# One transformer layer: two attention branches, gated mixing and squared-ReLU feed-forward

A Trainium2 kernel in Tile, and a series of changes to it. Each change is traced through the code, then its result is given.

The kernel streams 60 weight chunks from DRAM, all but the first through three rotating `raw` slots; ScalarE copies each chunk into an F32R tile `hi`, VectorE subtracts to form `lo`, and `mm3` builds a product from three matmuls. `run_slot` issues a chunk's matmuls in order and calls the events registered with `at` at fractions of that list, so loads, splits and evacuations are written between matmuls. In the last loop the chunks in `SEVEN` use seven block products instead of eight, with weight combinations that GpSimd DMAs build in the DRAM tiles `VD` and `v_load` brings into `VS["a"]` or `gx`. The products accumulate in PSUM, and `seven_sum`, `final_a` and `final_b` add the residual and apply the final row norm. Semaphores between engines and DMAs come from the tracked accesses of each tile, and a pool slot passes to a new tile only when the old one's accesses are done.

## The inputs

The reference program's inputs, by name, type and shape:

~~~text
x: float32 [1, 256, 1024]
norm1_g: float32 [1, 1024]
w_in: float32 [1, 1024, 4888]
cmp_pe_k: float32 [1, 32, 64]
cmp_pe_v: float32 [1, 32, 64]
cmp_k_w1: float32 [1, 2048, 64]
cmp_k_w2: float32 [1, 64, 64]
cmp_v_w1: float32 [1, 2048, 64]
cmp_v_w2: float32 [1, 64, 64]
w_up_nsa: float32 [1, 512, 1024]
w_up_moba: float32 [1, 512, 1024]
w_out: float32 [1, 1024, 1024]
norm2_g: float32 [1, 1024]
w_ff1: float32 [1, 1024, 4096]
w_ff2: float32 [1, 4096, 1024]
norm_f_g: float32 [1024]
~~~

## The kernel

This version passes the check below. Parts that the changes do not touch are left out, as marked.

~~~python
from contextlib import ExitStack
import concourse.bass as bass
import concourse.tile as tile
from concourse import mybir
from concourse._compat import with_exitstack
from concourse.masks import make_identity
F32 = mybir.dt.float32
F32R = mybir.dt.float32r
AF = mybir.ActivationFunctionType
ALU = mybir.AluOpType
AX = mybir.AxisListType.X
NEG = -3.0e38
EPS = 1e-6
NCMP = 15
CHUNKS = (
    [(s, i, n) for i in range(2) for s, n in (("kva", 1536), ("kvb", 1632))]
    + [(s, i, 2048) for s in ("q", "qm", "km", "vm") for i in range(2)]
    + [("gm", i, 2048) for i in range(8)]
    + [("upn", i, 2048) for i in range(2)]
    + [("upm", i, 2048) for i in range(2)]
    + [("wout", i, 2048) for i in range(4)]
    + [("ff1", i, 2048) for i in range(16)]
    + [("ff2", i, 2048) for i in range(16)]
)
NCH = len(CHUNKS)
SEVEN = tuple(range(1, 12))
FOUR = (4, 6, 8, 10)
C_Q, C_QM, C_KM, C_VM, C_GM, C_UPN, C_UPM, C_WOUT, C_FF1, C_FF2 = (
    4, 6, 8, 10, 12, 20, 22, 24, 28, 44)
K_MASK, K_COS, K_SIN, K_CMP, K_BDK, K_BDV, K_IND, K_N = 0, 128, 160, 192, 222, 254, 382, 386
S_PE, S_W2, S_N = 0, 32, 288
@with_exitstack
def hybrid_layer(ctx: ExitStack, tc: tile.TileContext, firstd, gxd, w, w1c, small, const, gf, out):
    nc = tc.nc
    act, dve, pool, pe = nc.scalar, nc.vector, nc.gpsimd, nc.tensor
    PS = bass.MemoryType.PSUM
    wp = ctx.enter_context(tc.tile_pool(name="wp", bufs=3))
    dp = ctx.enter_context(tc.tile_pool(name="dp", bufs=1, space=bass.MemoryType.DRAM))
    cp = ctx.enter_context(tc.tile_pool(name="cp", bufs=1))
    ps = ctx.enter_context(tc.tile_pool(name="ps", bufs=1, space=PS))
    at_stack = ExitStack()
    ap_ = at_stack.enter_context(tc.tile_pool(name="att", bufs=1))
    early_stack = ExitStack()
    ps_e = early_stack.enter_context(tc.tile_pool(name="ps_e", bufs=1, space=PS))
    ctx.enter_context(tc.manual_schedule())
    def bank(tag, name):
        return ps.tile([128, 512], F32, name=name, tag=tag)
    turn = {"acc": ["acc0", "acc1"], "tp": ["tp", "yb"]}
    def next_bank(kind):
        t = turn[kind]
        t.append(t.pop(0))
        return bank(t[-1], kind)
    def acc_tile():
        return next_bank("acc")
    def tp_tile():
        return next_bank("tp")
    pools = {}
    def s_tile(x):
        if "s" not in pools:
            early_stack.close()
            pools["s"] = at_stack.enter_context(tc.tile_pool(name="ps_s", bufs=1, space=PS))
        return pools["s"].tile([128, 2, 512], F32, name="S" + "ab"[x])
    raw, hi, lo = {}, {}, {}
    def seven(c):
        return c >= C_FF2 and c - C_FF2 in SEVEN
    def raw_tile(c):
        raw[c] = wp.tile([128, 2048], F32, name="raw")
    def load_part(c, i, parts, m=1):
        sec, j, n = CHUNKS[c]
        n = 1536 if seven(c) else n
        a, b = i * n // parts, (i + m) * n // parts
        nc.sync.dma_start(raw[c][:, a:b], w[sec][j - (sec == "kva"), :, a:b])
    def load(c):
        if c < NCH:
            raw_tile(c)
            n = 2 if c >= NCH - 2 or c == C_FF2 else 1
            for i in range(n):
                load_part(c, i, n)
    def split(c, part, parts=2, which=""):
        if c >= NCH:
            return
        n = CHUNKS[c][2]
        if part == 0 and c not in hi:
            hi[c] = wp.tile([128, 2048], F32R, name="whi")
            lo[c] = wp.tile([128, 2048], F32R, name="wlo")
        a, b = part * n // parts, (part + 1) * n // parts
        if seven(c):
            a, b = 0, 1536
            if part:
                return
        v = raw[c][:, a:b] if c else raw0[:, part]
        if which != "l":
            act.activation(hi[c][:, a:b], v, AF.Copy)
        if which != "h":
            dve.tensor_tensor(lo[c][:, a:b], v, hi[c][:, a:b].bitcast(F32),
                              op=ALU.subtract)
    zero = nc.const_aps.tensor(0.0, [128, 128], F32)
    warm = bank("yb", "yb")
    for _ in range(7):
        pe.matmul(warm[:, 0:128], zero, zero, start=True, stop=True, skip_group_check=True)
    VD, VS = {}, {}
    def v_blocks(i):
        return (w["ff2"][i].rearrange("p (a n) -> p a n", a=4),
                VD[i].rearrange("p (a n) -> p a n", n=512))
    def v_copy(i):
        VD[i] = dp.tile([128, 2048 if i in FOUR else 1536], F32, name=f"vd{i}")
        b, v = v_blocks(i)
        pool.dma_start(v[:, 0:2], b[:, 0:3:2, :])
        pool.dma_start(v[:, 2], b[:, 2, :])
    def v_add(i):
        b, v = v_blocks(i)
        pool.dma_start(v[:, 0:3], b[:, 3:4, :].to_broadcast([128, 3, 512]), accum_op=ALU.add)
        pool.dma_start(v[:, 2], b[:, 0, :], accum_op=ALU.add)
    def v_fourth(i):
        b, v = v_blocks(i)
        pool.dma_start(v[:, 3], v[:, 2])
        pool.dma_start(v[:, 3], b[:, 1, :], accum_op=ALU.add)
    def v_tile(i):
        if i not in VS:
            if "a" not in VS:
                VS["a"] = FB["p"].tile([128, 2048], F32, name="vv")
            VS[i] = gx[:, 16:] if SEVEN.index(i) % 2 else VS["a"]
        return VS[i]
    def v_load(i, a):
        s = slice(1024 * a, 1024 + (1024 if i in FOUR else 512) * a)
        nc.sync.dma_start(v_tile(i)[:, s], VD[i][:, s])
    ident = cp.tile([128, 128], F32, name="ident")
    make_identity(nc, ident)
    mhalf = cp.tile([128, 4], F32, name="mhalf")
    pool.memset(mhalf, -0.5)
    ones = cp.tile([128, 2], F32, name="ones")
    pool.memset(ones, 1.0)
    act.activation(mhalf[:, 2:4], mhalf[:, 0:2], AF.Exp)
    sm = ap_.tile([128, S_N], F32, name="sm")
    kc_ = ap_.tile([128, K_N], F32, name="kc")
    cp.tile([128, 40], F32, name="gap1")
    glr = ap_.tile([64, 2, 4, 32], F32, name="glr")
    kE = ap_.tile([128, 2, 16, 32], F32, name="kE")
    pcs = ap_.tile([128, 2, 4, 32], F32, name="pcs")
# ... lines 140 to 142 left out
    w1 = ap_.tile([128, 2, 16, 64], F32, name="w1", tag="w1")
    xsq = ap_.tile([128, 8, 256], F32, name="xsq", tag="early")
    gx = cp.tile([128, 16 + 2048], F32, name="gx")
    xT = gx[:, 16:].rearrange("p (k q) -> p k q", k=8)
    g0x = ap_.tile([128, 64 + 4 * 640], F32, name="g0x")
    x0, raw0 = (g0x[:, 16:16 + 2560].rearrange("p (k c) -> p k c", k=4)[:, :, a:b]
                for a, b in ((0, 256), (256, 640)))
    def load_x(c0, c1):
        nc.sync.dma_start(gx[:, c0:c1], gxd[:, c0:c1])
    def load_first(k):
        c0, c1 = (16 + 640 * k if k else 0), 16 + 640 * k + 640
        nc.sync.dma_start(g0x[:, c0:c1], firstd[:, c0:c1])
    raw_tile(1)
    for k in range(4):
        load_first(k)
        load_part(1, k, 4)
    raw_tile(2)
    for i in range(2):
        o = 16 + 1024 + 512 * i
        load_x(o, o + 512)
        load_part(2, i, 2)
    load(3)
    load(4)
    g1, g2 = g0x[:, 0:8], gx[:, 8:16]
    pe_sb = sm[:, S_PE:S_PE + 32].rearrange("p (s l) -> p s l", s=2)
    w2 = sm[0:64, S_W2:S_W2 + 256].rearrange("p (s c) -> p s c", s=2)
# ... lines 169 to 172 left out
    cp.tile([128, 104], F32, name="gap0")
    def act_pair(name, o):
        return (cp.tile([128, 2048 + e], F32R, name=name + n, tag="act" + n.upper())[:, o:o + 2048]
                .rearrange("p (k q) -> p k q", k=8) for n, e in (("h", 128), ("l", 16)))
    hTh, hTl = act_pair("hT", 16)
    def h_part(kt):
        x = x0[:, kt, :] if kt < 4 else xT[:, kt, :]
        if kt > 1:
            act.activation(hTh[:, kt, :], x, AF.Copy, scale=g1[:, kt:kt + 1])
        else:
            dve.tensor_scalar(hTh[:, kt, :], x, g1[:, kt:kt + 1], None, op0=ALU.mult)
        dve.scalar_tensor_tensor(hTl[:, kt, :], x, g1[:, kt:kt + 1],
                                 hTh[:, kt, :].bitcast(F32), op0=ALU.mult, op1=ALU.subtract)
    stat = cp.tile([128, 8], F32, name="stat")
    rstd = cp.tile([128, 2], F32, name="rstd")
    hrstd = stat[:, 4:6]
    def row_squares(i):
        a = slice(4 * i, 4 * i + 4)
        act.activation(xsq[:, a], xT[:, a] if i else x0, AF.Square)
    def row_sums(a, b, n):
        dve.tensor_tensor(xsq[:, a:a + n], xsq[:, a:a + n], xsq[:, b:b + n], op=ALU.add)
    def row_norm():
        tp = tp_tile()
        for t in range(2):
            mm(tp[:, 2 * t:2 * t + 2], xsq[:, 0, t * 128:(t + 1) * 128], ones, True, True)
        dve.tensor_scalar(stat[:, 0:2], tp[:, 0:4:2], 1.0 / 1024, EPS, op0=ALU.mult, op1=ALU.add)
        pool.tensor_tensor(rstd, stat[:, 0:2], mhalf[:, 0:2], op=ALU.pow)
        pool.tensor_scalar(hrstd, rstd, 0.5, None, op0=ALU.mult)
    ev = []
    def at(pos, f, *a):
        ev.append((pos, f, a))
    def run_slot(mms):
        n = len(mms)
        es = sorted(ev, key=lambda e: e[0])
        ev.clear()
        j = 0
        for i, m in enumerate(mms):
            while j < len(es) and es[j][0] <= i / n:
                es[j][1](*es[j][2])
                j += 1
            m()
        while j < len(es):
            es[j][1](*es[j][2])
            j += 1
    def mm(o, l, r, start, stop):
        pe.matmul(o, l, r, start=start, stop=stop, skip_group_check=True)
    def mm3(o, lh, ll, rh, rl, first, last, rl_last=False):
        if rl_last:
            return [lambda: mm(o, lh, rh, first, False),
                    lambda: mm(o, ll, rh, False, False),
                    lambda: mm(o, lh, rl, False, last)]
        return [lambda: mm(o, lh, rh, first, False),
                lambda: mm(o, lh, rl, False, False),
                lambda: mm(o, ll, rh, False, last)]
    def xstat(c, n, accs, kts):
# ... lines 228 to 230 left out
        if c < 3:
            order.sort(key=lambda e: e[1])
        if c < 2 or c == 3:
            for i, (x, y) in enumerate((((hTh, h), (hTl, h), (hTh, l)) * 4)):
                for t in range(2):
                    k = i // 3
                    r.append(lambda a=accs[t][:, :n], x=x[:, kts[k], t * 128:(t + 1) * 128],
                             y=y[:, k * n:(k + 1) * n], i=i: mm(a, x, y, i == 0 and c < 2, i == 11 and c == 3))
            return r
        for t, k in order:
# ... lines 241 to 246 left out
    def wstat(o, c, off, nk, ncol, ah, al, ks=None, first=0, last=None):
        r = []
        last = nk - 1 if last is None else last
        for k in (range(nk) if ks is None else ks):
            a = k * ncol + off
            r += mm3(o, hi[c][:, a:a + 128], lo[c][:, a:a + 128], ah[:, k, :], al[:, k, :],
                     k == first, k == last)
        return r
    def split_events(c, hs, ls):
        for i in range(2):
            at(hs[i], split, c + 2, i, 2, "h")
        for i in range(2):
            if ls[i] <= 1:
                at(ls[i], split, c + 2, i, 2, "l")
        if ls[1] <= 1 and not seven(c + 2) and not seven(c + 1):
            at(max(ls) + 0.05, load, c + 5)
    def std_events(c):
        if c == 9:
            split_events(c, (0.0, 0.06), (0.09, 0.46))
        elif c == 11:
            split_events(c, (0.0, 0.1005), (0.1008, 0.1015))
        elif 9 < c < 22 and c % 2:
            split_events(c, (0.0, 0.1005), (0.09, 0.1015))
        elif 9 <= c < 20:
            split_events(c, (0.0, 0.45), (0.3, 0.8))
        else:
            split_events(c, (0.0, 0.45), (0.3, 0.46))
    kva = ap_.tile([128, 2, 128], F32, name="kva", tag="kva")
    kcd = ap_.tile([128, 2, 4, 2, 64], F32, name="kcd")
    kvb = ap_.tile([128, 2, 408], F32, name="kvb")
    vm = ap_.tile([128, 2, 512], F32, name="vm")
    tm = {"kva": kva, "kvb": kvb, "vm": vm}
    def evac_tm(sec, t, acc, n):
        if sec == "kcd":
            act.activation(kcd[:, t], acc[:, 0:256].rearrange("p (a d) -> p a d", a=4)[:, :, None, :]
                           .to_broadcast([128, 4, 2, 64]), AF.Copy, scale=rstd[:, t:t + 1])
            return
        if sec == "kva":
            acc = acc[:, 256:384]
        act.activation(tm[sec][:, t, :], acc[:, :n], AF.Copy, scale=rstd[:, t:t + 1])
    def rope(z, nh):
        v = z.rearrange("p t (h d) -> p t h d", d=64)
        b = lambda a: a[:, :, None, :].to_broadcast([128, 2, nh, a.shape[-1]])
        ta = ap_.tile([128, 8, 16], F32, name="ropa")[:, :nh, :]
        tb = ap_.tile([128, 8, 16], F32, name="ropb")[:, :nh, :]
        for t in range(2):
            bb = lambda a: a[:, t, None, :].to_broadcast([128, nh, a.shape[-1]])
            dve.tensor_tensor(ta, v[:, t, :, 0:16], bb(cos), op=ALU.mult)
            dve.tensor_tensor(tb[:, :, 0:8], v[:, t, :, 8:16], bb(sin[:, :, 0:8]), op=ALU.mult)
            dve.tensor_tensor(tb[:, :, 8:16], v[:, t, :, 0:8], bb(sin[:, :, 8:16]), op=ALU.mult)
            dve.tensor_tensor(v[:, t, :, 0:16], ta, tb, op=ALU.add)
    def early_bank(t):
        return ps_e.tile([128, 512], F32, name=f"kvbacc{t}")
# ... lines 300 to 311 left out
    def split_evac(v, dst, q):
        first, h, l = dst
        w = v[:, :, 128:256] if q else v
        act.activation(h, w, AF.Copy)
        act.activation(first, v[:, :, 0:128], AF.Copy)
        dve.tensor_tensor(l, w, h.bitcast(F32), op=ALU.subtract)
    def qk_tiles(name, n, q):
        m = 128 if q else 256
        return (ap_.tile([128, n, 128], F32, name=name + "0"),
                ap_.tile([128, n, m], F32R, name=name + "h"),
                ap_.tile([128, n, m], F32R, name=name + "l"))
    def transp_k(src, dst, early=None):
        tp = tp_tile() if early is None else early_bank(early)
        for t in range(2):
            pe.transpose(tp[:, t * 128:(t + 1) * 128], src[:, t, :], ident)
        split_evac(tp[:, None, 0:256], dst, False)
    hid = ap_.tile([128, 64], F32, name="hid")
    bdk = ap_.tile([128, 32], F32, name="bdk")
    bdv = ap_.tile([128, 4, 128], F32, name="bdv")
    pcT = ap_.tile([128, 256], F32, name="pcT")
    gl = ap_.tile([64, 3, 64], F32, name="gl")
    gates = (ap_.tile([128, 56], F32, name="gates")[:, 0:48]
             .rearrange("p (b q t h) -> p b q t h", b=3, q=4, t=2))
    U = {}
# ... lines 336 to 351 left out
    def cmp_mlp1():
        tp = tp_tile()
        for l in range(16):
            for s in range(2):
                g = 32 * (2 * (l % 2) + s)
                mm(tp[g:g + 32, 0:64], kE[:, s, l, :], w1[:, s, l, :], l < 2, l >= 14)
        act.activation(hid, tp[:, 0:64], AF.Copy)
    def cmp_gelu():
        tp = tp_tile()
        for i in range(2):
            mm(tp[0:64, 0:64], hid, ident[:, 64 * i:64 * i + 64], i == 0, i == 1)
        act.activation(gl[:, 0], tp[0:64, 0:64], AF.Copy)
        dve.tensor_tensor(gl[:, 1], gl[:, 0], gl[:, 0], op=ALU.mult)
        dve.tensor_scalar(gl[:, 1], gl[:, 1], 0.044715, 1.0, op0=ALU.mult, op1=ALU.add)
        dve.tensor_tensor(gl[:, 1], gl[:, 1], gl[:, 0], op=ALU.mult)
        act.activation(gl[:, 2], gl[:, 1], AF.Tanh, scale=0.7978845608028654)
    def cmp_gelu_end():
        for s in range(2):
            a, b = (gl[:, i, None, 32 * s:32 * s + 30].to_broadcast([64, 4, 30]) for i in (2, 0))
            dve.scalar_tensor_tensor(glr[:, s, :, 0:30], a, 1.0, b, op0=ALU.add, op1=ALU.mult)
    def cmp_mlp2():
        tk = tp_tile()
        mm(tk[:, 0:32], w2[:, 0, :], glr[:, 0, 0, :], True, True)
        dve.tensor_tensor(bdk, tk[:, 0:32], kc_[:, K_BDK:K_BDK + 32], op=ALU.mult)
        tv = tp_tile()
        mm(tv[:, 0:128], glr[:, 1].rearrange("k p c -> k (p c)"), w2[:, 1, :], True, True)
        for p in range(4):
            dve.scalar_tensor_tensor(bdv[:, p, :], tv[:, 0:128], kc_[:, K_IND + p:K_IND + p + 1],
                                     kc_[:, K_BDV:K_BDV + 128], op0=ALU.mult, op1=ALU.mult)
    def gate_evac():
        for t in range(2):
            g = kvb[:, t, 384:408].rearrange("p (b q h) -> p b q h", b=3, q=4)
            act.activation(gates[:, :, :, t, :], g, AF.Tanh, scale=0.5)
        f = gates.rearrange("p b q t h -> p (b q t h)")
        dve.tensor_scalar(f, f, 1.0, 0.5, op0=ALU.add, op1=ALU.mult)
    qT = ap_.tile([128, 4, 256], F32, name="qT")
    qrT, qmT, kmT = (qk_tiles(n, 4, n != "km") for n in ("qr", "qm", "km"))
    ksT, kwT = (qk_tiles(n, 1, False) for n in ("ks", "kw"))
    st4 = ap_.tile([128, 128], F32, name="st4")[:, 0:64].rearrange("p (a b) -> p a b", a=4)
    def cmp_scores():
        tp = tp_tile()
        for p in range(4):
            mm(tp[32 * p:32 * p + 32, 0:256], bdk, qT[:, p, :], True, True)
        U["sT"] = ap_.tile([128, 256], F32, name="sT", tag="kva")
        act.activation(U["sT"], tp[:, 0:256], AF.Copy)
# ... lines 397 to 419 left out
    def cmp_probs_t():
        tp = tp_tile()
        for t in range(2):
            pe.transpose(tp[:, t * 128:(t + 1) * 128], pcs[:, t].rearrange("q p c -> q (p c)"),
                         ident)
        act.activation(pcT, tp[:, 0:256], AF.Copy)
    yTh = {m: ap_.tile([128, 4, 256], F32R, name=f"yTh{m}") for m in "nm"}
    yTl = {m: ap_.tile([128, 4, 256], F32R, name=f"yTl{m}") for m in "nm"}
    PAIRS = [[("n", p, 1), ("n", p, 2)] for p in range(4)] + [
        [("m", p, 0), ("m", p + 1, 0)] for p in (0, 2)]
    def d_scores(d):
        S = [s_tile(x) for x in range(2)]
# ... lines 432 to 443 left out
        U[d] = {"S": S, "P": ap_.tile([128, 4, 384], F32, name="P"),
                "st": ap_.tile([128, 4, 8], F32, name="ust", bufs=2)}
# ... lines 446 to 456 left out
    def d_exp(d, x):
        S, st, P = U[d]["S"], U[d]["st"], U[d]["P"]
        for t, a, b in ((0, 0, 128), (1, 128, 384)):
            for j in range(2):
                i = t * 4 + 2 * x + j
                act.activation(P[:, 2 * x + j, a:b], S[x][:, j, a:b], AF.Exp, scale=0.125,
                               bias=st[:, 1, i:i + 1], accum_out=st[:, 2, i:i + 1])
    def d_norm(d):
        st, P = U[d]["st"], U[d]["P"]
# ... lines 466 to 476 left out
    def d_trans(d):
        S, P = U[d]["S"], U[d]["P"]
        PT = ap_.tile([128, 4, 384], F32, name="PT", tag=("PT", "g0x")[d % 2])
        U[d]["PT"] = PT
        for x in range(2):
            for j in range(2):
                for c in (0, 128, 256):
                    pe.transpose(S[x][:, j, c:c + 128], P[:, 2 * x + j, c:c + 128], ident)
        act.activation(PT[:, 0:2], S[0][:, :, 0:384], AF.Copy)
        dve.tensor_copy(PT[:, 2:4], S[1][:, :, 0:384])
    def d_pv(d):
        PT = U[d]["PT"]
# ... lines 489 to 494 left out
        for x, (kind, p, b) in enumerate(PAIRS[d]):
            y = U["y"][:, p % 2]
            for t, n0 in ((0, 0), (1, 128)):
                for j in range(2):
# ... lines 499 to 502 left out
                    rhs = PT[:, 2 * x + j, 0:256] if t == 0 else PT[:, 2 * x + j, 256:384]
                    mm(y[j * 64:(j + 1) * 64, n0:256], v, rhs, kind == "m" and t == 0,
                       t == 1 and (kind == "m" or b == 2))
    def d_yevac(d):
        kind, p, _ = PAIRS[d][0]
        n = 1 if kind == "n" else 2
        y = U[d]["y"][:, p % 2:p % 2 + n]
        h, l = yTh[kind][:, p:p + n, :], yTl[kind][:, p:p + n, :]
        act.activation(h, y, AF.Copy)
        dve.tensor_tensor(l, y, h.bitcast(F32), op=ALU.subtract)
    def v_events(c):
        for j, i in enumerate(SEVEN):
            if c == 7 + 16 * j // (len(SEVEN) - 1):
                at(0.2, v_copy, i)
                at(0.7, v_add, i)
# ... lines 518 to 541 left out
    second = [ps_e.tile([128, 512], F32, name=f"kvbacc{t}") for t in range(2)]
# ... lines 543 to 556 left out
    row_sums(4, 6, 2)
    at(0.3, load, 5)
    at(0.3, nc.sync.dma_start, w1, w1c)
    at(0.75, row_sums, 4, 5, 1)
# ... lines 561 to 566 left out
    for c in range(2, 4):
        if c == 2:
            at(1.0, row_norm)
            for k in range(1, 4):
                at(1.01, split, 3, k, 4, "l")
            at(1.02, load, 6)
            at(1.03, split, 4, 0, 2, "h")
        else:
# ... lines 575 to 579 left out
            for k in range(2):
                at(0.35, split, 4, k, 2, "l")
            at(0.36, load, 7)
            for k in range(2):
                at(0.7, split, 5, k, 2, "h")
# ... lines 585 to 587 left out
    for sec, c0, n in groups:
        if sec in ("q", "qm", "km"):
            tm[sec] = ap_.tile([128, 2, 512], F32, name="qtm", bufs=2)
        if sec == "q":
            accs = [ps_e.tile([128, 512], F32, name=f"{sec}acc{t}") for t in range(2)]
        else:
            accs = [acc_tile(), acc_tile()]
        for i in range(2):
            c = c0 + i
            if c == 4:
# ... lines 598 to 603 left out
                at(0.3, split, 5, 1, 2, "l")
                at(0.35, load, 8)
                at(0.72, cmp_mlp1)
                split_events(c, (0.73, 0.78), (0.8, 0.9))
# ... lines 608 to 611 left out
            unit_events(c)
            v_events(c)
            if c == 5:
                at(0.05, gate_evac)
# ... lines 616 to 646 left out
    sgs = [ap_.tile([128, 2, 1024], F32, name="sga", tag="early"),
           ap_.tile([128, 2, 1024], F32, name="sgb", tag="w1")]
    def gm_evac(g, t, acc):
        act.activation(sgs[g // 2][:, t, (g % 2) * 512:(g % 2 + 1) * 512], acc, AF.Tanh,
                       scale=hrstd[:, t:t + 1])
    prev = []
    turn["acc"].insert(0, "tp")
    for g in range(4):
        accs = [acc_tile(), acc_tile()]
        for i in range(2):
            c = C_GM + 2 * g + i
            std_events(c)
            unit_events(c)
            v_events(c)
            for f, a in prev:
                at(0.02, f, *a)
# ... lines 663 to 668 left out
    def upn_evac(t, i, acc):
        v = sgs[0][:, t, i * 512:(i + 1) * 512]
        dve.scalar_tensor_tensor(v, v, 1.0, acc, op0=ALU.add, op1=ALU.mult)
    def upm_evac(t, i, acc, parts=1):
        n = 512 // parts
        for a in range(0, 512, n):
            va, vb = (s[:, t, i * 512 + a:i * 512 + a + n] for s in sgs)
            dve.scalar_tensor_tensor(vb, vb, 1.0, acc[:, a:a + n], op0=ALU.add, op1=ALU.mult)
            dve.tensor_tensor(va, va, vb, op=ALU.add)
    def mix_slices(t, i):
        return (slice(4 * i, 4 * i + 4), slice(t * 128, (t + 1) * 128))
    def mix_t(t, i, tp):
        for j in range(4):
            pe.transpose(tp[:, j * 128:(j + 1) * 128],
                         sgs[0][:, t, (4 * i + j) * 128:(4 * i + j + 1) * 128], ident)
        k, q = mix_slices(t, i)
        U["mx", t, i] = tp.rearrange("p (j q) -> p j q", j=4)
        act.activation(mxh[:, k, q], U["mx", t, i], AF.Copy, scale=0.5)
    def mix_l(t, i):
        k, q = mix_slices(t, i)
        dve.scalar_tensor_tensor(mxl[:, k, q], U["mx", t, i], 0.5, mxh[:, k, q].bitcast(F32),
                                 op0=ALU.mult, op1=ALU.subtract)
    for sec, c0, kind, evac in (("upn", C_UPN, "n", upn_evac), ("upm", C_UPM, "m", upm_evac)):
        for i in range(2):
# ... lines 693 to 701 left out
            unit_events(c)
            v_events(c)
            for f, a in prev:
                at(0.02, f, *a)
# ... lines 706 to 721 left out
    def two_blocks(c, ah, al, late=8, kinds=False):
# ... lines 723 to 731 left out
        for ks in order:
            for m in range(2):
                if not (kinds and ks[0]):
                    mms += wstat(outs[m], c, m * 128, 8, 256, ah, al, ks=ks, last=7)
        if kinds:
# ... lines 737 to 743 left out
    FB = {}
    def open_ff():
        at_stack.close()
        FB["p"] = ctx.enter_context(tc.tile_pool(name="ff", bufs=1))
        FB["o"] = ctx.enter_context(tc.tile_pool(name="ps_o", bufs=1, space=PS))
        p = FB["p"]
        p.tile([128, 48], F32, name="gap")
        for n in "hl":
            FB["h2" + n] = (p.tile([128, 2176 if n == "h" else 2096], F32R, name="h2" + n, tag="h2" + n)[:, 48:2096]
                            .rearrange("p (k q) -> p k q", k=8))
        p.tile([128, 80], F32, name="gap2")
        FB["sqh"] = p.tile([128, 32, 256], F32R, name="sqh")
        FB["sql"] = p.tile([128, 32, 256], F32R, name="sql")
        FB["x1"] = p.tile([128, 2, 1024], F32, name="x1")
        FB["scr"] = p.tile([128, 512], F32, name="fscr")
        FB["fst"] = p.tile([128, 24], F32, name="fst")
# ... lines 760 to 771 left out
    def lo_late(pos, c):
        for k in range(2):
            at(pos, split, c + 2, k, 2, "l")
        at(pos + 0.01, load, c + 5)
    def x1_rows(k2s, tiles):
        for k2, tp in zip(k2s, tiles):
            v = tp.rearrange("p (t d) -> p t d", t=2)
            for t in range(2):
                for m in range(2):
                    pe.transpose(v[:, t, m * 128:(m + 1) * 128],
                                 x1T[:, 2 * k2 + m, t * 128:(t + 1) * 128], ident)
            act.activation(FB["x1"][:, :, k2 * 256:(k2 + 1) * 256], v, AF.Copy)
    for i in range(4):
        c = C_WOUT + i
# ... lines 786 to 808 left out
    SS, TT = {}, {}
    def s_tiles(i, n):
        return [FB["sq" + n][:, 2 * i, 128:256]] + [
            SS[i, n][:, 128 * a:128 * a + 128] for a in range(3)]
    def s_sums(i, r):
        if not SS:
            FB["p"].tile([128, 40], F32, name="gap3")
            for n, e in (("h", 128), ("l", 16)):
                SS[n] = cp.tile([128, 2048 + e], F32R, name="s" + n, tag="act" + n.upper())
                SS[n + "x"] = FB["p"].tile([128, 384 * (len(SEVEN) - 5)], F32R, name="sx" + n)
        j = SEVEN.index(i)
        for n in "hl":
            SS[i, n] = (SS[n][:, 16 + 384 * j:400 + 384 * j] if j < 5 else
                        SS[n + "x"][:, 384 * (j - 5):384 * (j - 4)])
        S = [FB["scr"][:, 128 * a:128 * a + 128] for a in range(4)]
        A = [[r[:, k, 128 * t:128 * t + 128] for k in range(2)] for t in range(2)]
        for o, x, y, op in ((0, A[1][0], A[1][1], ALU.subtract), (2, A[0][0], A[1][0], ALU.subtract),
                            (1, S[0], A[0][0], ALU.subtract), (3, A[0][1], S[1], ALU.add)):
            dve.tensor_tensor(S[o], x, y, op=op)
    def s_split(i):
        for h, l, v in ((s_tiles(i, "h")[0], s_tiles(i, "l")[0], FB["scr"][:, 0:128]),
                        (SS[i, "h"], SS[i, "l"], FB["scr"][:, 128:512])):
            act.activation(h, v, AF.Copy)
            dve.tensor_tensor(l, v, h.bitcast(F32), op=ALU.subtract)
    def t_sums(c):
        v = VS[c - C_FF2]
        dve.tensor_tensor(v[:, 1536:2048], raw[c][:, 512:1024], v[:, 1024:1536], op=ALU.add)
    def t_hi(c, a):
        if not TT:
            for n in "hl":
                TT[n] = FB["p"].tile([128, 2176 if n == "h" else 2096], F32R, name="t" + n, tag="h2" + n)[:, 0:2048]
        v = slice(1024 * a, 1024 * a + 1024)
        act.activation(TT["h"][:, v], VS[c - C_FF2][:, v], AF.Copy)
    def t_lo(c, a):
        v = slice(1024 * a, 1024 * a + 1024)
        dve.tensor_tensor(TT["l"][:, v], VS[c - C_FF2][:, v], TT["h"][:, v].bitcast(F32),
                          op=ALU.subtract)
    def ff1_evac(i, outs, whole):
        r = FB["p"].tile([128, 2, 256], F32, name="ur", bufs=2)
        rf = r.rearrange("p a q -> p (a q)")
        h, l = (FB[n][:, 2 * i:2 * i + 2, :].rearrange("p a q -> p (a q)") for n in ("sqh", "sql"))
        if whole is None:
            for m in range(2):
                act.activation(r[:, m], outs[m], AF.Relu)
        else:
            act.activation(rf, whole, AF.Relu)
        act.activation(h, rf, AF.Square)
        act.activation(rf, rf, AF.Square)
        dve.tensor_tensor(l, rf, h.bitcast(F32), op=ALU.subtract)
        if i in SEVEN:
            s_sums(i, r)
    def x1_squares(t):
        o = FB["sqh"][:, 0:4, :].rearrange("p a q -> p (a q)")
        act.activation(o, FB["x1"][:, t, :], AF.Square, accum_out=FB["fst"][:, t:t + 1])
    def rstd2():
        fst = FB["fst"]
        dve.tensor_scalar(fst[:, 2:4], fst[:, 0:2], 1.0 / 1024, EPS, op0=ALU.mult, op1=ALU.add)
        dve.reciprocal(fst[:, 4:6], fst[:, 2:4])
    for i in range(16):
        c = C_FF1 + i
        if i == 0:
            lo_late(0.03, c - 1)
            split_events(c, (0.1, 0.45), (0.5, 0.5))
        else:
            std_events(c)
        for f, a in prev:
            at(0.02, f, *a)
        if i - 1 in SEVEN:
            at(0.55, s_split, i - 1)
        if 3 <= i <= 9 and i % 2:
            at(0.3, v_fourth, FOUR[i // 2 - 1])
        if i == 15:
            at(0.85, x1_rows, range(4), [FB["o"].tile([128, 512], F32, name=f"o{t}_{a}")
                                        for t in range(2) for a in (0, 512)])
        if i in (11, 15):
            for a in range(2):
                at(0.25 if i == 11 else 0.87, v_load, SEVEN[(i - 11) // 4], a)
        mms, outs, whole = two_blocks(c, FB["h2h"], FB["h2l"], 6 if i == 0 else 8)
        run_slot(mms)
        prev = [(ff1_evac, (i, outs, whole))]
    PARTS = {0: [(0, 0, 512), (0, 512, 512)], 1: [(1, 0, 512), (1, 512, 512)]}
    LAST = [(1, 512, 256), (1, 768, 256)]
    ops = {p: FB["o"].tile([128, 512], F32, name=f"o{p[0]}_{p[1]}") for p in PARTS[0] + PARTS[1]}
    whole = ops[PARTS[1][1]]
    ops[LAST[0]] = whole
    fst, x1, scr = FB["fst"], FB["x1"], FB["scr"]
    PP = {"C11": ops[PARTS[0][0]], "C12": ops[PARTS[0][1]], "C21": ops[PARTS[1][0]]}
    xo = x1
    xg = gx[:, 16:].rearrange("p (t d) -> p t d", t=2)
    def ff2_mms(i, p):
        c = C_FF2 + i
        t, c0, n = p
        r = []
        for k in range(2):
            kt = 2 * i + k
            lh, ll = (FB[a][:, kt, t * 128:(t + 1) * 128] for a in ("sqh", "sql"))
            a = k * 1024 + c0
            r += mm3(ops[p][:, 0:n], lh, ll, hi[c][:, a:a + n], lo[c][:, a:a + n],
                     kt == (28 if p == LAST[1] else 0),
                     kt == (27 if p == PARTS[1][1] else 31))
        return r
    def seven_mms(i):
        c = C_FF2 + i
        sq = lambda t, k: tuple(FB[a][:, 2 * i + k, t * 128:(t + 1) * 128] for a in ("sqh", "sql"))
        S = list(zip(*(s_tiles(i, n) for n in "hl")))
        B = [tuple(w[c][:, 512 * a:512 * a + 512] for w in (hi, lo)) for a in range(4)]
        T = [tuple(TT[n][:, 512 * a:512 * a + 512] for n in "hl") for a in range(4)]
        r = []
        for name, a, b in (("P1", sq(0, 0), B[0]), ("C11", sq(0, 1), B[1]), ("C12", S[3], B[2]),
                           ("P5", S[0], T[0]), ("P7", S[2], T[1]), ("P6", S[1], T[2]),
                           ("C21", sq(1, 1), T[3])):
            own = name[0] == "P"
            r += mm3(PP[name], *a, *b, own and i == SEVEN[0], own and i == SEVEN[-1],
                     name in ("P5", "P6", "P7", "C21"))
        return r
    UU = {}
    def seven_sum(t):
        add = lambda o, v, r: dve.scalar_tensor_tensor(o, v, r, o, op0=ALU.mult, op1=ALU.add)
        s1 = scr[:, 0:512]
        if t == 0:
            UU[2], UU[3] = (FB["p"].tile([128, 2, 256], F32, name="ur", bufs=2)
                            .rearrange("p a q -> p (a q)") for _ in range(2))
            act.activation(s1, PP["P1"], AF.Copy)
            dve.tensor_tensor(UU[2], PP["P6"], s1, op=ALU.add)
            dve.tensor_tensor(UU[3], PP["P7"], UU[2], op=ALU.add)
            dve.tensor_tensor(UU[2], PP["P5"], UU[2], op=ALU.subtract)
            add(x1[:, 0, 0:512], s1, fst[:, 4:5])
            add(x1[:, 0, 512:1024], UU[2], fst[:, 4:5])
        else:
            add(x1[:, 1, 0:512], UU[3], fst[:, 5:6])
            dve.tensor_tensor(UU[3], PP["P5"], UU[3], op=ALU.subtract)
            add(x1[:, 1, 512:1024], UU[3], fst[:, 5:6])
    def final_a(p, j):
        t, c0, n = p
        s = slice(c0, c0 + n)
        st = fst[:, 8 + 6 * t:14 + 6 * t]
        dve.scalar_tensor_tensor(xo[:, t, s], ops[p][:, 0:n], fst[:, 4 + t:5 + t],
                                 x1[:, t, s], op0=ALU.mult, op1=ALU.add)
        if p == LAST[1]:
            dve.tensor_tensor_reduce(xg[:, t, s], xo[:, t, s], xo[:, t, s], 1.0 / 1024,
                                     st[:, 3:4], ALU.mult, ALU.add, st[:, 4:5])
        else:
            act.activation(scr[:, 0:n], xo[:, t, s], AF.Square, scale=1.0 / 32,
                           accum_out=st[:, j:j + 1])
        dve.tensor_tensor(xg[:, t, s], xo[:, t, s], VS["a"][:, s], op=ALU.mult)
        if j == 1:
            dve.tensor_scalar(st[:, 3:4], st[:, 0:1], EPS, None, op0=ALU.add)
    def row_sum(t, j):
        st = fst[:, 8 + 6 * t:14 + 6 * t]
        dve.tensor_tensor(st[:, 3:4], st[:, j:j + 1], st[:, 3:4], op=ALU.add)
    def final_b(t):
        st = fst[:, 8 + 6 * t:14 + 6 * t]
        if t == 0:
            row_sum(0, 1)
            pool.tensor_tensor(st[:, 5:6], st[:, 3:4], mhalf[:, 0:1], op=ALU.pow)
            parts = (0, 640, 0), (640, 1024, 1)
        else:
            act.activation(st[:, 2:3], st[:, 4:5], AF.Sqrt, bias=st[:, 1:2])
            dve.reciprocal(st[:, 5:6], st[:, 2:3])
            parts = (0, 192, 1), (192, 1024, 0)
        rows = out[t * 128:(t + 1) * 128, :]
        for a, b, eng in parts:
            v = xg[:, t, a:b]
            if eng:
                act.activation(v, v, AF.Copy, scale=st[:, 5:6])
            else:
                dve.tensor_scalar(v, v, st[:, 5:6], None, op0=ALU.mult)
            (nc.scalar if eng else nc.sync).dma_start(rows[:, a:b], v)
    def first_part():
        dve.scalar_tensor_tensor(xo[:, 1, 768:1024], whole[:, 256:512], fst[:, 5:6],
                                 x1[:, 1, 768:1024], op0=ALU.mult, op1=ALU.add)
    order = PARTS[0] + PARTS[1]
    SPLITS = {i: ((i + 2 if i < 3 else i + 1, 0),) for i in (0, 1, 2, 4, 5, 6, 7, 8, 9, 10)}
    SPLITS.update({11: ((12, 0), (12, 1), (13, 0)), 12: ((13, 1), (14, 0), (14, 1)),
                   13: ((15, 0), (15, 1))})
    for i in range(15):
        c = C_FF2 + i
        S0, S1, S2 = (i + k in SEVEN for k in range(3))
        for n, (j, k) in enumerate(SPLITS.get(i, ())):
            a = 0.0 if i > SEVEN[-1] else 0.2 if S0 else 0.3
            at(a + 0.1 * n, split, C_FF2 + j, k, 2, "h")
            at(a + 0.11 + 0.1 * n, split, C_FF2 + j, k, 2, "l")
        if S0:
            at(0.0, t_hi, c, 1)
            at(0.01, t_lo, c, 1)
            n = SEVEN.index(i) + 2
            for a in range(2):
                if n < len(SEVEN):
                    at(0.025, v_load, SEVEN[n], a)
            if n == len(SEVEN) - 1:
                at(0.026, load_part, c + 3, 1, 2)
        if S1:
            if i + 1 not in FOUR:
                at(0.55 if S0 else 0.1, t_sums, c + 1)
            at(0.72 if S0 else 0.15, t_hi, c + 1, 0)
            at(0.73 if S0 else 0.16, t_lo, c + 1, 0)
            if i + 3 != SEVEN[-1]:
                at(0.56, load, c + 4)
            else:
                at(0.56, raw_tile, c + 4)
                at(0.57, load_part, c + 4, 0, 2)
        if i == SEVEN[-1]:
            at(0.57, load, c + 4)
        if i == SEVEN[-1] + 1:
            at(0.3, lambda: nc.sync.dma_start(VS["a"][:, 0:1024],
                                              gf[None, :].to_broadcast([128, 1024])))
        if i > 12:
            at(0.3 if i < 14 else 0.06, seven_sum, i - 13)
        if i == 3:
            for t in range(2):
                at(0.25, x1_squares, t)
        if i == 13:
            at(0.29, rstd2)
        for f, a in prev:
            at(0.02, f, *a)
        prev = []
        if i == SEVEN[0]:
            PP.update((n, bank(t, n)) for n, t in
                      (("P5", "acc0"), ("P7", "acc1"), ("P6", "tp"), ("P1", "yb")))
        if i in SEVEN:
            run_slot(seven_mms(i))
        elif i < 14:
            run_slot([m for p in order for m in ff2_mms(i, p)])
        else:
            ops[LAST[1]] = bank("yb", "yb")
            at(0.0, lambda: act.activation(mhalf[:, 2:4], ones, AF.Sqrt))
            at(0.05, first_part)
            at(0.23, final_a, PARTS[0][0], 0)
            at(0.43, final_a, PARTS[0][1], 1)
            at(0.46, final_b, 0)
            at(0.64, final_a, PARTS[1][0], 0)
            at(0.83, final_a, LAST[0], 1)
            run_slot([m for p in PARTS[0] + PARTS[1][:1] + LAST for m in ff2_mms(14, p) + ff2_mms(15, p)])
    final_a(LAST[1], 2)
    final_b(1)
def _blocks(a, rows, cols):
    R, C = a.shape
    a = a.reshape(R // rows, rows // 128, 128, C // cols, cols)
    a = a.transpose(3, 0, 2, 1, 4)
    return a.reshape(-1, 128, rows // 128 * cols)
def _layout(np, inp):
    f = np.float32
    win = np.asarray(inp["w_in"])[0]
    c = np.ascontiguousarray
    kv = win[:, 512:1280].reshape(1024, 6, 128)
    gn = win[:, 1280:1304].reshape(1024, 2, 4, 3).transpose(0, 3, 2, 1).reshape(1024, 24)
    q = win[:, 0:512].reshape(1024, 2, 4, 64).transpose(0, 2, 1, 3).reshape(1024, 512)
    m = win[:, 1304:2840].reshape(1024, 3, 512)
    gm = win[:, 2840:]
    upn = np.asarray(inp["w_up_nsa"])[0].reshape(2, 4, 64, 1024).transpose(1, 0, 2, 3)
# ... lines 1059 to 1072 left out
    }
    for i in SEVEN:
        d["ff2"][i] = d["ff2"][i].reshape(128, 4, 512)[:, [0, 2, 3, 1]].reshape(128, 2048)
    w1 = np.stack([np.asarray(inp[n])[0].reshape(16, 128, 64).transpose(1, 0, 2)
                   for n in ("cmp_k_w1", "cmp_v_w1")], 1)
    cols = [np.asarray(inp[n])[0].reshape(8, 128).T for n in ("norm1_g", "norm2_g")]
    xT = np.asarray(inp["x"])[0].T.reshape(8, 128, 256).transpose(1, 0, 2).reshape(128, 2048)
    gx = np.concatenate(cols + [xT], 1)
    first = np.concatenate(cols + [a for k in range(4) for a in
                                   (xT[:, 256 * k:256 * k + 256], kva[0, :, 384 * k:384 * k + 384])], 1)
# ... lines 1083 to 1103 left out
    return ({k: c(v) for k, v in d.items()}, c(w1), c(small), con,
            c(np.asarray(inp["norm_f_g"])), c(gx), c(first))
def kernel(**inputs):
    import numpy as np
    import concourse.bacc as bacc
    from concourse.bass_utils import run_bass_kernel_spmd
    nc = bacc.Bacc("TRN2", target_bir_lowering=False, num_devices=1,
                   dynamic_dma_scratch_size=4096)
    w, w1, small, con, gf, gx, first = _layout(np, inputs)
    arrays = {}
    def ext(name, a):
        arrays[f"in_{name}_dram"] = a
        return nc.dram_tensor(f"in_{name}_dram", a.shape, F32, kind="ExternalInput").ap()
    aps = {k: ext(k, v) for k, v in w.items()}
    args = [ext("first", first), ext("gx", gx), aps, ext("w1", w1), ext("small", small), ext("const", con), ext("gf", gf)]
    out = nc.dram_tensor("out_0_dram", (256, 1024), F32, kind="ExternalOutput").ap()
    with tile.TileContext(nc) as tc:
# ... lines 1121 to 1124 left out
~~~

## The check

Each version is built for the chip and then run in the instruction-level simulator with its race detector on. The run must end, and the outputs must be finite and agree with the reference within bounds. A version can fail by a data race (a PSUM bank conflict among them), a semaphore race, a deadlock, NaN or inf, wrong values, a read of memory that it has not written, or a refusal by the build. The simulator fills memory that was never written with NaN and refuses most reads of bytes that still belong to an earlier tile. Tile gives a tile its slot at its first write; tiles of one tag take their slots in the order in which the code first writes them, while other ready work may be reordered; a deadlock over slots is found when the kernel is built.

## Change 1, to the kernel above

~~~diff
--- before.py
+++ after.py
@@ -73,7 +73,7 @@
     def load(c):
         if c < NCH:
             raw_tile(c)
-            n = 2 if c >= NCH - 2 or c == C_FF2 else 1
+            n = 2 if c >= NCH - 4 else 1
             for i in range(n):
                 load_part(c, i, n)
     def split(c, part, parts=2, which=""):
@@ -857,11 +857,11 @@
         dve.tensor_tensor(l, rf, h.bitcast(F32), op=ALU.subtract)
         if i in SEVEN:
             s_sums(i, r)
-    def x1_squares(t):
-        o = FB["sqh"][:, 0:4, :].rearrange("p a q -> p (a q)")
-        act.activation(o, FB["x1"][:, t, :], AF.Square, accum_out=FB["fst"][:, t:t + 1])
-    def rstd2():
+    def rstd2(t):
         fst = FB["fst"]
+        act.activation(gx[:, 16:1040], FB["x1"][:, t, :], AF.Square, accum_out=fst[:, t:t + 1])
+        if t == 0:
+            return
         dve.tensor_scalar(fst[:, 2:4], fst[:, 0:2], 1.0 / 1024, EPS, op0=ALU.mult, op1=ALU.add)
         dve.reciprocal(fst[:, 4:6], fst[:, 2:4])
     for i in range(16):
@@ -951,7 +951,7 @@
             act.activation(scr[:, 0:n], xo[:, t, s], AF.Square, scale=1.0 / 32,
                            accum_out=st[:, j:j + 1])
         dve.tensor_tensor(xg[:, t, s], xo[:, t, s], VS["a"][:, s], op=ALU.mult)
-        if j == 1:
+        if j == 0:
             dve.tensor_scalar(st[:, 3:4], st[:, 0:1], EPS, None, op0=ALU.add)
     def row_sum(t, j):
         st = fst[:, 8 + 6 * t:14 + 6 * t]
@@ -995,18 +995,12 @@
             for a in range(2):
                 if n < len(SEVEN):
                     at(0.025, v_load, SEVEN[n], a)
-            if n == len(SEVEN) - 1:
-                at(0.026, load_part, c + 3, 1, 2)
         if S1:
             if i + 1 not in FOUR:
                 at(0.55 if S0 else 0.1, t_sums, c + 1)
             at(0.72 if S0 else 0.15, t_hi, c + 1, 0)
             at(0.73 if S0 else 0.16, t_lo, c + 1, 0)
-            if i + 3 != SEVEN[-1]:
-                at(0.56, load, c + 4)
-            else:
-                at(0.56, raw_tile, c + 4)
-                at(0.57, load_part, c + 4, 0, 2)
+            at(0.56, load, c + 4)
         if i == SEVEN[-1]:
             at(0.57, load, c + 4)
         if i == SEVEN[-1] + 1:
@@ -1014,11 +1008,9 @@
                                               gf[None, :].to_broadcast([128, 1024])))
         if i > 12:
             at(0.3 if i < 14 else 0.06, seven_sum, i - 13)
-        if i == 3:
+        if i == SEVEN[-1] + 1:
             for t in range(2):
-                at(0.25, x1_squares, t)
-        if i == 13:
-            at(0.29, rstd2)
+                at(0.01, rstd2, t)
         for f, a in prev:
             at(0.02, f, *a)
         prev = []
~~~

The change squares `x1` inside `rstd2`, using `gx[:, 16:1040]` as scratch after the last `SEVEN` chunk, adds `EPS` at `j == 0`, and replaces the hand-placed half loads with `load`, which halves the last four chunks. Two things are to be checked: whether `gx[:, 16:1040]` holds no live `VS` data when `rstd2` writes it, and whether both halves of `raw[C_FF2 + 12]` land before `split` reads them.

`VS` alternates by `SEVEN.index(i) % 2`, so chunk 10 is the last one placed in `gx[:, 16:]`; chunk 11 goes to `VS["a"]`. Chunk 10 is loaded in trip `i` = 8, and `t_hi` and `t_lo` read it at 0.72 and 0.73 of trip 9 and at 0.0 and 0.01 of trip 10. `rstd2` writes at 0.01 of trip 12, and `final_a` rewrites `xg` in trip 14 before `final_b` reads it. `x1` is still unscaled there, since `seven_sum` first adds to it, and first reads `fst[:, 4:5]`, in trip 13. The scratch holds nothing live. `EPS` joins `st[:, 0:1]` right after its own `accum_out`, ahead of `row_sum` and the reduce.

`C_FF2 + 12` is 56, equal to `NCH - 4`, so `load` at 0.56 of trip 8 issues columns 0:1024 and 1024:2048. Its slot comes from chunk 9, last read by `t_sums` at 0.55. `split` reads the halves from 0.2 to 0.41 of trip 11, and both DMAs are tracked as its producers. All 2048 columns are in place.

Verdict: it passes the check.

Result: the version passed the check.

## Change 2, on top of change 1

~~~diff
--- before.py
+++ after.py
@@ -951,7 +951,7 @@
             act.activation(scr[:, 0:n], xo[:, t, s], AF.Square, scale=1.0 / 32,
                            accum_out=st[:, j:j + 1])
         dve.tensor_tensor(xg[:, t, s], xo[:, t, s], VS["a"][:, s], op=ALU.mult)
-        if j == 0:
+        if j == 1:
             dve.tensor_scalar(st[:, 3:4], st[:, 0:1], EPS, None, op0=ALU.add)
     def row_sum(t, j):
         st = fst[:, 8 + 6 * t:14 + 6 * t]
~~~

The change moves the step in `final_a` that writes `st[:, 0:1]` plus `EPS` to `st[:, 3:4]` from the call with `j == 0` to the call with `j == 1`. Two things are to be checked: whether `st[:, 3:4]` is written before `row_sum` and the `tensor_tensor_reduce` of `LAST[1]` read it, and whether each row's sum counts every part and `EPS` exactly once.

`st` is `fst[:, 8 + 6 * t:14 + 6 * t]`. For row block 0, `final_a` at 0.23 of trip 14 puts its square sum in `st[:, 0:1]`. The call at 0.43 has `j == 1`; it puts its own sum in `st[:, 1:2]` and then writes `st[:, 3:4]`. `row_sum` follows inside `final_b` at 0.46. For row block 1 the writes stand at 0.64 and 0.83, and `tensor_tensor_reduce` for `LAST[1]` is called after `run_slot` returns. The Trainium skill's VectorE page says that its drain alone does not make a same-engine read after write safe; here the semaphore comes from the tracked accesses to `fst`. The write precedes both readers.

Row block 0 ends as `st[:, 0:1]` + `EPS` + `st[:, 1:2]`, columns 0:512 and 512:1024. In row block 1 the reduce starts from `st[:, 0:1]` + `EPS` and adds columns 768:1024 into `st[:, 4:5]`; `AF.Sqrt` adds `st[:, 1:2]`, columns 512:768, as bias. `LAST[1]` has `j` = 2 and skips the `EPS` step. Every part and `EPS` count once.

Verdict: it passes the check.

Result: the version passed the check.

## Change 3, to the kernel above

~~~diff
--- before.py
+++ after.py
@@ -875,8 +875,7 @@
             at(0.02, f, *a)
         if i - 1 in SEVEN:
             at(0.55, s_split, i - 1)
-        if 3 <= i <= 9 and i % 2:
-            at(0.3, v_fourth, FOUR[i // 2 - 1])
+        v_events(c)
         if i == 15:
             at(0.85, x1_rows, range(4), [FB["o"].tile([128, 512], F32, name=f"o{t}_{a}")
                                         for t in range(2) for a in (0, 512)])
@@ -926,8 +925,7 @@
         add = lambda o, v, r: dve.scalar_tensor_tensor(o, v, r, o, op0=ALU.mult, op1=ALU.add)
         s1 = scr[:, 0:512]
         if t == 0:
-            UU[2], UU[3] = (FB["p"].tile([128, 2, 256], F32, name="ur", bufs=2)
-                            .rearrange("p a q -> p (a q)") for _ in range(2))
+            UU[2], UU[3] = xg[:, 1, 0:512], xg[:, 1, 512:1024]
             act.activation(s1, PP["P1"], AF.Copy)
             dve.tensor_tensor(UU[2], PP["P6"], s1, op=ALU.add)
             dve.tensor_tensor(UU[3], PP["P7"], UU[2], op=ALU.add)
~~~

The change replaces the `v_fourth` calls in the `FF1` loop with `v_events(c)` and places `UU[2]` and `UU[3]` in `xg[:, 1]` instead of `ur` tiles. Two things are to be checked: whether the fourth block of `VD[i]` is written for each `i` in `FOUR` before `v_load` reads it, and whether `xg[:, 1]` is free from `seven_sum(0)` until `seven_sum(1)` has read it.

For `i` in `FOUR`, `v_copy` makes `VD[i]` 2048 columns wide and writes blocks 0 to 2; `v_add` adds into the same three. Only `v_fourth` writes block 3, columns 1536:2048. `v_events(c)` never calls it: it registers `v_copy` and `v_add` where `c == 7 + 16 * j // (len(SEVEN) - 1)`, which runs from 7 to 23. The feed-forward chunks where it is now called are 28 to 43, so it registers nothing and the fourth block stays unwritten.

In trip `i` = 2 of the last loop `n` is 1 + 2 = 3, so `v_load(SEVEN[3], a)` fetches chunk 4. With `a` = 1 and 4 in `FOUR`, the slice is 1024:2048. Half of that source, 128 × 512 = 65536 elements of `VD[4]`, is memory never written, which the simulator holds as NaN. `t_sums` skips `FOUR`, so nothing would replace those columns before `t_hi`.

The second place holds: `xg[:, 1]` last served chunk 10 in trip 10, `seven_sum` uses it at 0.3 of trip 13 and 0.06 of trip 14, and `final_a` writes it from 0.64. The load of `VD[4]` comes long before.

Verdict: it produces NaN or inf.

Result: the version produced NaN or inf.

~~~text
NonfiniteError: vd4_937 has 65536 nan elements, 50%
~~~
